# Hybrid recurrent and windowed-attention layer with feed-forward, prompt and sample tokens

A Trainium2 kernel in Tile, and a series of changes to it. Each change is traced through the code, then its result is given.

The kernel normalises 512 prompt and 32 sample tokens, projects them, runs windowed attention and a gated linear recurrence, and ends with a convolved feed-forward layer. Matrix operands are split into a high and a low float32r part, and three matmuls stand for one product. Each `step` after the first issues the matmuls of one weight column for one token half and then calls `tick`, which splits further weights, resumes the generators in `side` and runs deferred callbacks from `late`, `after` and `last`, while `mids` holds callbacks for a later point. Tiles come from tagged pools, among them 10 temps slots, 3 `psm` slots and 5 `psx` slots; the Trainium skill's page "PSUM — Partial Sum Buffer" gives 8 banks of 512 fp32 per partition, so these two pools use all of PSUM. `manual_schedule` keeps the code's order on the tensor engine throughout and on act, dve and pool during the mixer, and Tile adds the waits between engines from the recorded reads and writes.

## The inputs

The reference program's inputs, by name, type and shape:

~~~text
x_prompt: float32 [1, 512, 1024]
x_sample: float32 [8, 4, 1024]
state_lru_h: float32 [1, 8, 1024]
state_lru_conv: float32 [1, 8, 3, 1024]
cache_win_k: float32 [1, 8, 128, 2, 128]
cache_win_v: float32 [1, 8, 128, 2, 128]
state_ffn_conv: float32 [1, 8, 2, 8192]
norm_mix_pre: float32 [1, 1024]
norm_mix_post: float32 [1, 1024]
norm_ffn_pre: float32 [1, 1024]
norm_ffn_post: float32 [1, 1024]
w_in: float32 [1, 1024, 4608]
conv_lru_w: float32 [1, 4, 1024]
conv_lru_b: float32 [1, 1024]
lru_wr: float32 [1, 8, 128, 128]
lru_br: float32 [1, 1024]
lru_wi: float32 [1, 8, 128, 128]
lru_bi: float32 [1, 1024]
lru_lambda: float32 [1, 1024]
w_lru_o: float32 [1, 1024, 1024]
w_attn_o: float32 [1, 1024, 1024]
w_out: float32 [1, 1024, 1024]
attn_sink: float32 [1, 8]
rel_bias: float32 [32, 8]
w_up: float32 [1, 1024, 8192]
ffn_conv_w: float32 [1, 3, 8192]
ffn_conv_b: float32 [1, 8192]
w_down: float32 [1, 4096, 1024]
~~~

## The kernel

This version passes the check below. Parts that the changes do not touch are left out, as marked.

~~~python
import math
from contextlib import ExitStack
import numpy as np
import concourse.bass as bass
import concourse.tile as tile
from concourse import mybir
from concourse.masks import make_identity
from concourse._compat import with_exitstack
F32 = mybir.dt.float32
F32R = mybir.dt.float32r
AF = mybir.ActivationFunctionType
ALU = mybir.AluOpType
AX = mybir.AxisListType
P = 128
D = 1024
KD = D // P
SEQ = 512
DB = 8
DT = 4
NS = DB * DT
NT = SEQ + NS
HALF = ((0, 256), (256, NT))
HALF2 = ((0, 272), (272, NT))
HN = 272
BP = SEQ - HN
NH = 8
NKV = 2
HD = 128
WIN = 128
NBK = 32
DFF = 4096
FLAT = SEQ + 7 * DB
FLATU = SEQ + 6 * DB
NEG = -1.0e30
EPS = 1e-6
SCALE = HD ** -0.5
SKEY = 2 * WIN + NKV * NS
S_BUFS = 53
W_BUFS = 12
T_BUFS = 10
RAW_BUFS = 5
SLOT = 568
CH = 4
CHAIN = 10
AHEAD = 4
LOADS = 10
E_BUFS = 5
RG_APART = 0
APART = ()
DN_BUFS = 2
SUMS = (4, 3)
NORM_TICKS = (3.5, 1)
YS = (0.5, 0.5)
HP = 150
NSTART = (1, 0.5)
YA = (0.5, 0.5)
YB = (0.5, 0.5)
EARLY = 4
PLAIN = 6
FB = (1.0,)
LASTS = 4
HELD = 5
TY = 1
TX = 4
DNS = 5
LAST_PLACES = {29: ('p3', 'p1', 'a22'), 30: ('p3', 'p1', 'a22'), 31: ('p1', 'a22')}
FIRST = 5
ATTN = (8, 10, 12, 14, 16, 18, 20, 22, 24, 27, 30, 33, 36, 39, 42, 45)
SAMPLE = (41, 46)
WARM = 5
KEEP = 3
FILL = 1
TURNED = 8
GATES = (51, 53, 55, 57, 73, 74, 75, 76)
EXPS = (58, 59, 60, 61, 78, 79, 80, 81)
SCANS = (62, 63, 65, 67, 82, 83, 85, 86)
def _bucket(d):
    n = np.maximum(d, 0)
    nf = np.maximum(n, 1).astype(np.float32)
    large = 16 + (np.log(nf / np.float32(16)) / np.float32(math.log(8.0)) * np.float32(16)).astype(np.int32)
    return np.where(n < 16, n, np.minimum(large, NBK - 1))
def _shape_constants():
    t = np.arange(WIN)
    ohp = np.zeros((NBK, WIN), np.float32)
    ohp[_bucket(WIN - 1 - t), t] = 1.0
    ohs = np.zeros((DT, NBK, SKEY), np.float32)
    msk = np.full((2, DB // 2, NH, DT, SKEY), NEG, np.float32)
    for tq in range(DT):
        for kv in range(NKV):
            hs = slice(4 * kv, 4 * kv + 4)
            for j in range(WIN):
                dd = tq + WIN - j
                if 0 <= dd < WIN:
                    ohs[tq, _bucket(np.array(dd)), kv * WIN + j] = 1.0
                    msk[:, :, hs, tq, kv * WIN + j] = 0.0
            for b in range(DB):
                for tk in range(DT):
                    dd = tq - tk
                    if 0 <= dd < WIN:
                        col = 2 * WIN + kv * NS + b * DT + tk
                        ohs[tq, _bucket(np.array(dd)), col] = 1.0
                        msk[b // 4, b % 4, hs, tq, col] = 0.0
    hsel = np.zeros((NH, DB // 2, NH, DT), np.float32)
    for h in range(NH):
        hsel[h, :, h, :] = 1.0
    return {
        "c_ohp": ohp,
        "c_ohs": ohs.reshape(DT * NBK, SKEY),
        "c_msk": msk.reshape(2, P, SKEY),
        "c_hsel": hsel.reshape(NH, P),
    }
@with_exitstack
def hawk_step(ctx, tc, I, O):
    nc = tc.nc
    act, dve, pool, pe = nc.scalar, nc.vector, nc.gpsimd, nc.tensor
    keep = ctx.enter_context(tc.tile_pool(name="const", bufs=1))
    sp = ctx.enter_context(tc.tile_pool(name="slots", bufs=S_BUFS))
    wp = ctx.enter_context(tc.tile_pool(name="wsplit", bufs=W_BUFS))
    tp = ctx.enter_context(tc.tile_pool(name="temps", bufs=T_BUFS))
    rp = ctx.enter_context(tc.tile_pool(name="raw", bufs=RAW_BUFS))
    smp = ctx.enter_context(tc.tile_pool(name="small", bufs=4))
    psm = ctx.enter_context(tc.tile_pool(name="psm", bufs=3, space=bass.MemoryType.PSUM))
    psx = ctx.enter_context(tc.tile_pool(name="psx", bufs=5, space=bass.MemoryType.PSUM))
    drp = ctx.enter_context(tc.tile_pool(name="scratch", bufs=1, space=bass.MemoryType.DRAM))
    ctx.enter_context(tc.manual_schedule(engines={pe.engine}))
    mixer = ExitStack()
    cp = mixer.enter_context(tc.tile_pool(name="mixer_const", bufs=1))
    mixer.enter_context(tc.manual_schedule(engines={act.engine, dve.engine, pool.engine}))
    def S(name, dt=F32):
        return sp.tile([P, SLOT], dt, tag="s", name=name)
    def T(name, dt=F32):
        return tp.tile([P, FLAT + 4], dt, tag="t", name=name)
    def RAW(name):
        return rp.tile([P, D], F32, tag="raw", name=name)
    def PM(name):
        return psm.tile([P, 512], F32, tag="mm", name=name)
    def PX(name):
        return psx.tile([P, 512], F32, tag="aux", name=name)
    def SM(name, shape, tag="sm"):
        return smp.tile(shape, F32, tag=tag, name=name)
    def f32(ap):
        return ap.bitcast(F32)
    def mm(out, l, r, start, stop):
        pe.matmul(out, l, r, start=start, stop=stop)
    def sub(out, a, b):
        dve.tensor_tensor(out=out, in0=a, in1=b, op=ALU.subtract)
    def mul(out, a, b):
        dve.tensor_tensor(out=out, in0=a, in1=b, op=ALU.mult)
    def add(out, a, b):
        dve.tensor_tensor(out=out, in0=a, in1=b, op=ALU.add)
    def stt(out, a, s_, b, op0, op1):
        dve.scalar_tensor_tensor(out=out, in0=a, scalar=s_, in1=b, op0=op0, op1=op1)
    side, now, serial, late, last, mids, after = [], [0], [0], [], [], [], []
    def start_at(t, gen):
        serial[0] += 1
        side.append([t, serial[0], gen])
    def sides():
        for e in sorted((e for e in side if e[0] <= now[0]), key=lambda e: e[:2]):
            try:
                e[0] = now[0] + (next(e[2]) or 1)
            except StopIteration:
                side.remove(e)
    def tick(target=0, dt=1):
        now[0] += dt
        todo = late[:]
        late.clear()
        split = [wsplit_hi(u) for u in wclaim(target)]
        parts_ = [sides, lambda: [f() for f in todo]]
        for f in parts_ if now[0] < TURNED else parts_[::-1]:
            f()
        for f in after:
            f()
        after.clear()
        for u in split:
            wsplit_lo(*u)
        for f in last:
            f()
        last.clear()
    def flush():
        while side or late:
            tick()
    ones = keep.tile([P, P], F32, name="ones")
    pool.memset(ones, 1.0)
    ident = keep.tile([P, P], F32, name="ident")
    make_identity(nc, ident)
    epst = keep.tile([P, 1], F32, name="epst")
    pool.memset(epst, EPS)
# ... lines 188 to 206 left out
    def wname(i):
        return "_".join(str(z) for z in order[i])
    def wload(i):
        key = order[i]
        raw = wraw[i] = rp.tile([P, KD, P], F32, tag="raw", name="raw_" + wname(i))
        if key[0] == "wg":
            for z, nme in enumerate(("lru_wr", "lru_wi")):
                nc.sync.dma_start(out=raw[:, 4 * z:4 * z + 4, :],
                                  in_=I[nme][0, 4 * key[1]:4 * key[1] + 4].rearrange("n c d -> c n d"))
        else:
            nc.sync.dma_start(out=raw, in_=wsrc(key))
    def wclaim(target):
        target = min(target, 2 * len(order))
        for i in range(len(wraw), min(len(order), (target + 1) // 2 + 2)):
            if target:
                wload(i)
        got = list(range(wnext[0], target))
        wnext[0] = max(wnext[0], target)
        return got
    def wsplit_hi(un, eng=None):
        i, u = un // 2, un % 2
        hl = []
        for x in "hl":
            if order[i] in in_slots:
                t_ = S(f"w{x}{u}_{wname(i)}", F32R)[:, 0:512]
                t_ = t_.rearrange("p (k n) -> p k n", k=4)
            else:
                t_ = wp.tile([P, 4, P], F32R, tag="w", name=f"w{x}{u}_{wname(i)}")
            hl.append(t_)
        raw = wraw[i][:, 4 * u:4 * u + 4, :]
        if eng is None:
            act.activation(hl[0], raw, AF.Copy)
        else:
            eng.tensor_copy(hl[0], raw)
        wunits[un] = hl
        return raw, hl
    def wsplit_lo(raw, hl, eng=None):
        (eng or dve).tensor_tensor(out=hl[1], in0=raw, in1=f32(hl[0]), op=ALU.subtract)
    def upto(key, a, look):
        return 2 * (wpos[key] + look) + a + 1
    class Full:
        def __init__(self, name, half=HALF):
            self.name, self.half, self.t = name, half, {}
        def alloc(self, k):
            new = S if k or self.name not in APART else (lambda nm, dt: cp.tile([P, SLOT], dt, name=nm))
            self.t[k] = (new(f"{self.name}H{k}", F32R), new(f"{self.name}L{k}", F32R))
            return self.t[k]
        def get(self, k, a, j):
            lo, hi = self.half[a]
            return self.t[k][j][:, lo:hi]
    class Pairs:
        half = HALF2
        def __init__(self, name):
            self.name, self.t = name, {}
        def get(self, k, a, j):
            if (k // 2, a) not in self.t:
                self.t[k // 2, a] = [S(f"{self.name}{x}{k // 2}_{a}", F32R) for x in "HL"]
            return self.t[k // 2, a][j][:, (k % 2) * HN:(k % 2 + 1) * HN]
# ... lines 265 to 275 left out
    def mmhalf(ps, key, X, a, ks=range(KD)):
        n = X.half[a][1] - X.half[a][0]
        for k in ks:
# ... lines 279 to 282 left out
            mm(ps[:, :n], wl, xh, False, k == KD - 1)
    def step(key, X, a, done, target=None, look=2, quick=False):
        first_ = key == order[0] and a == 0
        ps = first_ps if first_ else PM("pm" + "_".join(str(z) for z in key) + f"_{a}")
        if first_:
            pass
        elif quick:
            mmhalf(ps, key, X, a, range(4))
            now[0] += 0.5
            sides()
            mmhalf(ps, key, X, a, range(4, 8))
            done(a, ps)
        elif len(wunits) <= 2 * FIRST and a == 0 and key in order[1:3]:
            mmhalf_low_last(ps, key, X, a)
        else:
            mmhalf(ps, key, X, a)
        tick(upto(key, a, look) if target is None else target, 0.5 if quick else 1)
        if first_:
            after.append(lambda: mids.insert(1, lambda: done(a, ps)))
        elif not quick:
            (last if len(wunits) <= 2 * FIRST and a == 0 else late).append(lambda: done(a, ps))
    xp = I["x_prompt"][0]
    xs = I["x_sample"].rearrange("b t d -> (b t) d")
    TOK = [(i * P, P, xp[i * P:(i + 1) * P, :]) for i in range(4)] + [(SEQ, NS, xs)]
    rows_a = cp.tile([32, P], F32, name="rows_a")
    act.dma_start(out=rows_a[0:8, :], in_=I["norm_mix_pre"].rearrange("o (k p) -> (o k) p", p=P))
    warm = keep.tile([P, 1], F32, name="warm")
    act.activation(warm, epst, AF.Sqrt)
    xt = {}
    def xload(i, halves=(0, 1)):
        t0, n, src = TOK[i]
        for z in halves:
            xt[i, z] = S(f"x{i}_{z}")
            nc.sync.dma_start(out=xt[i, z][:n, 0:512], in_=src[:, 512 * z:512 * z + 512])
    raw0 = wraw[0] = rp.tile([P, KD, P], F32, tag="raw", name="raw_" + wname(0))
    for z in range(2):
        xload(0, (z,))
        xload(1, (z,))
        nc.sync.dma_start(out=raw0[:, 4 * z:4 * z + 4, :], in_=wsrc(order[0])[:, 4 * z:4 * z + 4, :])
    wload(1)
    relx = cp.tile([NBK, NH], F32, name="relx")
    nc.sync.dma_start(out=relx, in_=I["rel_bias"])
    ohp = T("ohp")[:NBK, 0:WIN]
    nc.sync.dma_start(out=ohp, in_=I["c_ohp"])
    xload(2)
    wload(2)
    xload(3)
    xload(4)
    wload(3)
    wload(4)
    for r, nme in ((8, "norm_mix_post"), (16, "norm_ffn_pre"), (24, "norm_ffn_post")):
        nc.sync.dma_start(out=rows_a[r:r + 8, :], in_=I[nme].rearrange("o (k p) -> (o k) p", p=P))
    pv = keep.tile([P, 96], F32, name="pv")
    pw = PM("ps_warm")
    ps0 = PX("ps_rows_a0")
    def dummy(z):
        mm(pw[:, (z % 4) * P:(z % 4 + 1) * P], ones, ones, True, True)
    for z in range(WARM):
        dummy(z)
    pe.transpose(ps0[:, 0:8], rows_a[0:8, :], ident[0:8, 0:8])
    for z in range(KEEP):
        dummy(z)
    G_PRE, G_POST, G_FPRE, G_FPOST, C_W, C_B, C_BR, C_BI, C_LAM = 0, 8, 16, 24, 32, 64, 72, 80, 88
    def newton_rstd(r, v, s_, sq):
        act.activation(s_, sq, AF.Sqrt, scale=1.0 / D, bias=epst)
        dve.tensor_scalar(v, sq, 1.0 / D, EPS, ALU.mult, ALU.add)
        dve.reciprocal(r, s_)
        mul(s_, r, r)
        stt(s_, s_, -0.5, v, ALU.mult, ALU.mult)
        stt(r, s_, 1.5, r, ALU.add, ALU.mult)
# ... lines 353 to 355 left out
    ss = cp.tile([P, 4, 5], F32, name="ss")
    dve.memset(ss, 1.0)
    def xsquare(i, z, on_act):
        n = TOK[i][1]
        j_, x_, o_ = T(f"jk{i}_{z}")[:n, 0:512], xt[i, z][:n, 0:512], ss[:n, z, i:i + 1]
        if on_act:
            act.activation(j_, x_, AF.Square, accum_out=o_)
        else:
            dve.scalar_tensor_tensor(out=j_, in0=x_, scalar=1.0, in1=x_, op0=ALU.mult, op1=ALU.mult, accum_out=o_)
    def xsquares(i):
        xsquare(i, 0, True)
        xsquare(i, 1, False)
    def xrstd(lo, hi):
        c = slice(lo, hi)
        add(ss[:, 0, c], ss[:, 0, c], ss[:, 1, c])
        newton_rstd(ss[:, 1, c], ss[:, 3, c], ss[:, 2, c], ss[:, 0, c])
    def xtile(i, k):
        n = TOK[i][1]
        return xt[i, k // 4][:n, (k % 4) * P:(k % 4 + 1) * P]
    def hsplit(k, a, ps):
        g = pv[:, G_PRE + k:G_PRE + k + 1]
        act.activation(h.get(k, a, 0), ps, AF.Copy, scale=g)
        stt(h.get(k, a, 1), ps, g, f32(h.get(k, a, 0)), ALU.mult, ALU.subtract)
    xsquare(0, 0, True)
    xsquare(1, 0, False)
    act.copy(pv[:, 0:8], ps0[:, 0:8])
    u0, u1 = wclaim(2)
    first_ps = PM("pm_first")
    def first_mm(k, i0, i1, start=False, stop=False):
        mm(first_ps[:, :256], wunits[k // 4][i0][:, k % 4, :], h.get(k, 0, i1), start, stop)
    ps_ta = []
    def turn_a(z):
        for kk in (2 * z, 2 * z + 1):
            ps_ta.append(PX(f"ps_ta{kk}"))
            for q in range(4):
                pe.transpose(ps_ta[-1][:, q * P:(q + 1) * P], xtile(q % 2, 2 * kk + q // 2), ident)
    def first_low(z):
        for k in range(4 * z, 4 * z + 4):
            first_mm(k, 1, 0, stop=k == KD - 1)
    turn_a(0)
    for z in range(FILL):
        dummy(z)
    ks = (0, 2, 1, 3, 4, 6, 5, 7)
    for q, k in enumerate(ks):
# ... lines 400 to 404 left out
        first_mm(k, 0, 0, start=q == 0)
        if q not in (0, 4):
            first_mm(ks[q - 1], 0, 1)
        if q == 3:
# ... lines 409 to 412 left out
    first_low(1)
    xsquare(1, 1, False)
    xn = [S(f"xn{k}") for k in range(KD)]
    xdram = drp.tile([KD, P, NT], F32, name="xdram")
    tb = []
    def keep_a(k):
        act.copy(xn[k][:, 0:256], ps_ta[k // 2][:, k % 2 * 256:k % 2 * 256 + 256])
    def keep_b(k, ps):
        (dve.tensor_copy if k % 4 > 1 else act.copy)(xn[k][:, 256:NT], ps[:, :288])
    def put_away():
        for k in range(KD):
            pool.dma_start(out=xdram[k], in_=xn[k][:, 0:NT])
            yield
    rep = cp.tile([P, NT], F32, name="rep")
    rq = cp.tile([P, 4], F32, name="rq")
    def turn_b(ks):
        for k in ks:
            ps = PX(f"ps_tb{k}")
            for i in (2, 3, 4):
                t0, n, _ = TOK[i]
                pe.transpose(ps[:, t0 - 256:t0 - 256 + n], xtile(i, k), ident[:n, :n])
            tb.append(ps)
            last.append(lambda k=k, ps=ps: hsplit(k, 1, ps[:, :288]))
        last.extend(lambda k=k, ps=tb[k]: keep_b(k, ps) for k in ks)
    ps_ohp = []
    def roots(i0, i1):
        dg = T(f"dg_{i0}")
        t0 = TOK[i0][0]
        spans = [(TOK[i][0] - t0, TOK[i][1], i) for i in range(i0, i1)]
        n = spans[-1][0] + spans[-1][1]
        last.append(lambda: xrstd(i0, i1))
        for o, w, i in spans:
            last.append(lambda o=o, w=w, i=i: dve.tensor_scalar(dg[:, o:o + w], ident[:, :w], ss[:, 1, i:i + 1], None,
                                                                ALU.mult))
        yield
        def spread_roots():
            ps = PX(f"ps_rep{i0}")
            mm(ps[:, 0:n], ones, dg[:, 0:n], True, True)
            if not i0:
                mm(ps[:NH, 256:256 + WIN], relx, ohp, True, True)
                ps_ohp.append(ps)
            act.copy(rep[:, t0:t0 + n], ps[:, 0:n])
        if i0:
            spread_roots()
        else:
            mids.insert(0, spread_roots)
    def norms():
        xsquare(0, 1, True)
        yield from roots(0, 2)
        yield
        last.extend(lambda k=k: keep_a(k) for k in range(6))
        last.append(lambda: xsquares(2))
        yield
        turn_b(range(4))
        last.extend(lambda k=k: keep_a(k) for k in (6, 7))
        yield
        turn_b(range(4, KD))
        last.extend(lambda i=i: xsquares(i) for i in (3, 4))
        yield
        yield from roots(2, 5)
        dve.tensor_scalar(rq, ss[:, 1, 0:4], SCALE, None, ALU.mult)
    rows_b = cp.tile([64, P], F32, name="rows_b")
    nc.sync.dma_start(out=rows_b[0:32, :], in_=I["conv_lru_w"].rearrange("o t (k p) -> (o t k) p", p=P))
    for r, nme in ((32, "conv_lru_b"), (40, "lru_br"), (48, "lru_bi"), (56, "lru_lambda")):
        nc.sync.dma_start(out=rows_b[r:r + 8, :], in_=I[nme].rearrange("o (k p) -> (o k) p", p=P))
    fv = keep.tile([P, 256], F32, name="fv")
    rows_f = cp.tile([P, 2, P], F32, name="rows_f")
# ... lines 480 to 483 left out
    cc = cp.tile([P, 8], F32, name="cc")
    cneg = cp.tile([P, 8], F32, name="cneg")
    la = cp.tile([P, 8], F32, name="la")
    lz = cp.tile([P, 8], F32, name="lz")
    lz2 = cp.tile([P, 8], F32, name="lz2")
# ... lines 489 to 493 left out
    stT = cp.tile([P, KD, 32], F32, name="stT")
    def params():
        ps = PX("ps_rows")
        pe.transpose(ps[:, 0:32], rows_a[:, :], ident[:32, :32])
        pe.transpose(ps[:, 32:96], rows_b[:, :], ident[:64, :64])
        pe.transpose(ps[:, 128:256], rows_f[:, 0, :], ident)
        pe.transpose(ps[:, 256:384], rows_f[:, 1, :], ident)
        px = PX("ps_st")
        for k in range(KD):
            pe.transpose(px[:, k * 32:(k + 1) * 32], st_rows[k // 4][:32, (k % 4) * P:(k % 4 + 1) * P], ident[:32, :32])
        yield
        dve.tensor_copy(pv[:, 8:96], ps[:, 8:96])
# ... lines 506 to 509 left out
        act.activation(la, lam, AF.Abs)
        act.activation(la, la, AF.Exp, scale=-1.0)
        dve.tensor_scalar(lz, la, 2.0, None, ALU.add)
        dve.reciprocal(lz, lz)
        yield
# ... lines 515 to 518 left out
        for n in (13, 11, 9, 7, 5, 3, 1):
            pmul(cc, cc, lz2)
            pool.tensor_scalar(cc, cc, 1.0 / n, None, ALU.add)
        pmul(cc, cc, lz)
        pool.tensor_scalar(la, lam, -1.0, 0.0, ALU.mult, ALU.max)
        pool.tensor_scalar(cc, cc, 2.0, None, ALU.mult)
        pool.tensor_tensor(out=cc, in0=cc, in1=la, op=ALU.add)
        pool.tensor_scalar(cneg, cc, -8.0, None, ALU.mult)
        pool.tensor_scalar(cc, cc, 8.0, None, ALU.mult)
        yield
    sinkb = cp.tile([P, NH], F32, name="sinkb")
    nc.sync.dma_start(out=sinkb, in_=I["attn_sink"].partition_broadcast(P))
    sink8 = cp.tile([NH, 1], F32, name="sink8")
    nc.sync.dma_start(out=sink8, in_=I["attn_sink"].rearrange("o h -> h o"))
    hsel = cp.tile([NH, P], F32, name="hsel")
    nc.sync.dma_start(out=hsel, in_=I["c_hsel"])
    sinkr = cp.tile([P, 1], F32, name="sinkr")
    lt = cp.tile([P, DB // 2, NH, DT], F32, name="lt")
    pool.memset(lt, 0.0)
    rel4 = cp.tile([P, NH], F32, name="rel4")
    for t in range(DT):
        nc.sync.dma_start(out=rel4[32 * t:32 * t + 32, :], in_=I["rel_bias"])
    biasS = cp.tile([P, 2, SKEY], F32, name="biasS")
    rscr = drp.tile([NH, 3 * WIN], F32, name="rscr")
    rrep = [drp.tile([2, P, 3 * WIN], F32, name=f"rrep{hp}") for hp in range(4)]
    btab = {}
    rvec = T("rvec")[:NH, 0:3 * WIN]
    def attn_tables():
        pool.memset(rvec, NEG)
        yield
        mids.append(lambda: dve.tensor_copy(rvec[:, WIN:2 * WIN], ps_ohp[0][:NH, 256:256 + WIN]))
        mids.append(lambda: pool.dma_start(out=rscr, in_=rvec))
        yield
    def sample_tables():
        for t in range(DT):
            for b in range(DB // 2):
                pool.tensor_copy(lt[32 * t:32 * t + 32, b, :, t], rel4[32 * t:32 * t + 32, :])
        ohs = T("ohs")[:, 0:SKEY]
        nc.sync.dma_start(out=ohs, in_=I["c_ohs"])
        mk = []
        for g in range(2):
            m_ = T(f"mk{g}")[:, 0:SKEY]
            nc.sync.dma_start(out=m_, in_=I["c_msk"][g])
            mk.append(m_)
        yield 2
        ps = PX("ps_bs")
        mm(ps[:, 0:SKEY], lt.rearrange("p b h t -> p (b h t)"), ohs, True, True)
        mm(ps[:, 384:385], hsel, sink8, True, True)
        yield
        dve.tensor_copy(sinkr, ps[:, 384:385])
        for g in range(2):
            add(biasS[:, g, :], ps[:, 0:SKEY], mk[g])
        yield
    def load_rep(hp):
        r = rscr[2 * hp:2 * hp + 2, :]
        pool.dma_start(out=rrep[hp], in_=bass.AP(r.tensor, r.offset, [[3 * WIN, 2], [0, P], [1, 3 * WIN]]))
    def load_btab(hp):
        bt = S(f"btab{hp}")[:, 0:512].rearrange("p (h j) -> p h j", h=2)
        src = rrep[hp][:, :, :]
        a = bass.AP(src.tensor, src.offset + WIN - 1, [[3 * WIN - 1, P], [3 * WIN * P, 2], [1, 2 * WIN]])
        pool.dma_start(out=bt, in_=a)
        btab[hp] = bt
    def cache_shift():
        for src, dst in (("cache_win_k", "s_win_k"), ("cache_win_v", "s_win_v")):
            act.dma_start(out=O[dst][0, :, 0:WIN - DT, :, :].rearrange("b j k d -> b (j k d)"),
                           in_=I[src][0, :, DT:WIN, :, :].rearrange("b j k d -> b (j k d)"))
        yield
    qs = cp.tile([P, DB, NH, DT], F32, name="qs")
    kn = cp.tile([P, NKV, NS], F32, name="kn")
    vn = cp.tile([P, NKV, NS], F32, name="vn")
    Q, K, V, A = Full("q"), Full("k"), Full("v"), Full("a")
    def split_ps(X, k, a, ps, extra=()):
        n = HALF[a][1] - HALF[a][0]
        act.activation(X.get(k, a, 0), ps[:, :n], AF.Copy)
        for dst, src in extra:
            act.copy(dst, src)
        sub(X.get(k, a, 1), ps[:, :n], f32(X.get(k, a, 0)))
    def scaled(dst, ps, a):
        lo, hi = HALF[a]
        mul(dst, ps[:, :hi - lo], rep[:, lo:hi])
    def q_done(hd, a, ps):
        if a == 0:
            Q.alloc(hd)
            split_ps(Q, hd, a, ps)
        else:
            split_ps(Q, hd, a, ps, [(qs[:, :, hd, :], ps[:, 256:288].rearrange("p (b t) -> p b t", b=DB))])
# ... lines 605 to 612 left out
    def k_done(kv, a, ps):
        t = T(f"ks{kv}_{a}")
        scaled(t[:, 0:HALF[a][1] - HALF[a][0]], ps, a)
        if a == 0:
            K.alloc(kv)
            last.append(lambda: split_ps(K, kv, a, t))
        else:
            kt = SM(f"klast{kv}", [P, P])
            last.append(lambda: split_ps(K, kv, a, t, [(kn[:, kv, :], t[:, 256:288]), (kt, t[:, 128:256])]))
            start_at(now[0] + 2, k_out(kv, kt))
    vtmp = {}
    def v_tok(kv, v):
        px = PX(f"pv{kv}")
        for n in range(4):
            pe.transpose(px[:, n * P:(n + 1) * P], v[:, n * P:(n + 1) * P], ident)
        yield
        vh, vl = V.alloc(kv)
        act.activation(vh[:, 0:512], px, AF.Copy)
        sub(vl[:, 0:512], px, f32(vh[:, 0:512]))
        vo = SM(f"vout{kv}", [P, P])
# ... lines 633 to 635 left out
    def v_done(kv, a, ps):
# ... lines 637 to 641 left out
        if a == 1:
            act.copy(vn[:, kv, :], v[:, SEQ:NT])
            start_at(now[0] + 1, v_tok(kv, v))
    def softmax_a(s3, nh, sink, nm):
        st = SM("st_" + nm, [P, 6, 2], "st")
        mx, ng, sm, dn, ex = (st[:, z, :nh] for z in range(5))
        dve.tensor_reduce(mx, s3, AX.X, ALU.max)
        dve.tensor_tensor(out=mx, in0=mx, in1=sink, op=ALU.max)
        dve.tensor_scalar(ng, mx, -1.0, None, ALU.mult)
        sub(dn, sink, mx)
        for j in range(nh):
            act.activation(s3[:, j, :], s3[:, j, :], AF.Exp, bias=ng[:, j:j + 1], accum_out=sm[:, j:j + 1])
        act.activation(ex, dn, AF.Exp)
        return sm, ex
    def softmax_b(s3, nh, sm, ex):
        add(sm, sm, ex)
        dve.reciprocal(sm, sm)
        for j in range(nh):
            after.append(lambda j=j: act.activation(s3[:, j, :], s3[:, j, :], AF.Copy, scale=sm[:, j:j + 1]))
    def scale_qs():
        r = rep[:, SEQ:NT].rearrange("p (b t) -> p b t", b=DB)
        for hd in range(NH):
            mul(qs[:, :, hd, :], qs[:, :, hd, :], r)
        yield
    pvps = {}
    def attn_unit(hp, n):
        kv, np_ = hp // 2, n // 2
        nk = 1 if n == 0 else 2
        w = nk * P
        k0 = (n + 1) * P - w
        kh, kl = (K.t[kv][j][:, k0:k0 + w] for j in range(2))
        ps = PX(f"psc{hp}_{n}")
        for j in range(2):
            qh, ql = (Q.t[2 * hp + j][z][:, n * P:(n + 1) * P] for z in range(2))
            o = ps[:, j * w:(j + 1) * w]
            mm(o, qh, kh, True, False)
            mm(o, ql, kh, False, False)
            mm(o, qh, kl, False, True)
        yield
        s = T(f"s{hp}_{n}")
        s3 = s[:, 0:2 * w].rearrange("p (h j) -> p h j", h=2)
        stt(s3, ps[:, 0:2 * w].rearrange("p (h j) -> p h j", h=2), rq[:, n:n + 1], btab[hp][:, :, 2 * WIN - w:2 * WIN],
            ALU.mult, ALU.add)
        se = softmax_a(s3, 2, sinkb[:, 2 * hp:2 * hp + 2], f"{hp}_{n}")
        yield
        softmax_b(s3, 2, *se)
        yield
        pt = PX(f"pt{hp}_{n}")
        for ch in range(nk):
            for j in range(2):
                pe.transpose(pt[:, (2 * ch + j) * P:(2 * ch + j + 1) * P], s3[:, j, ch * P:(ch + 1) * P], ident)
        yield
        tH, tL = T(f"tH{hp}_{n}", F32R), T(f"tL{hp}_{n}", F32R)
        act.activation(tH[:, 0:2 * w], pt[:, 0:2 * w], AF.Copy)
        sub(tL[:, 0:2 * w], pt[:, 0:2 * w], f32(tH[:, 0:2 * w]))
        yield
# ... lines 698 to 718 left out
    vnt = cp.tile([NKV * NS, HD], F32, name="vnt")
# ... lines 720 to 732 left out
    def sample_attn(g):
# ... lines 734 to 769 left out
        pe.transpose(px[:, 0:P], s[:, 0:P], ident)
        pe.transpose(px[:, P:2 * P], s[:, P:2 * P], ident)
        pe.transpose(px[:64, 2 * P:3 * P], s[:, 2 * P:SKEY], ident)
        yield
        pt = T(f"spt{g}")
        dve.tensor_copy(pt[:, 0:2 * P], px[:, 0:2 * P])
        dve.tensor_copy(pt[:64, 2 * P:3 * P], px[:64, 2 * P:3 * P])
        po = PX(f"pso{g}")
        mm(po[:, 0:HD], pt[:64, 2 * P:3 * P], vnt, True, False)
        for kv in range(NKV):
            for b in range(4):
# ... lines 781 to 786 left out
        px = PX(f"psot{g}")
        pe.transpose(px[:, 0:P], so, ident)
        yield
        ov = px[:, 0:P].rearrange("p (b h t) -> p b h t", b=4, h=NH)
        for hd in range(NH):
            oh, ol = (A.t[hd][z][:, SEQ + 16 * g:SEQ + 16 * g + 16].rearrange("p (b t) -> p b t", b=4)
                      for z in range(2))
            act.activation(oh, ov[:, :, hd, :], AF.Copy)
            sub(ol, ov[:, :, hd, :], f32(oh))
    stage = cp.tile([P, KD, 36], F32, name="stage")
    L = Full("l", HALF2)
    xrt, xc, rg, lt_t = {}, {}, {}, {}
    def xr_done(c, a, ps):
# ... lines 800 to 802 left out
            pool.tensor_copy(xr[:, SEQ + 3:SEQ + 3 + 7 * DB].rearrange("p (b i) -> p b i", b=DB)[:, :, 0:3],
                             stT[:, c, 0:24].rearrange("p (b i) -> p b i", b=DB))
            scaled(xr[:, 3:259], ps, 0)
            return
        xr = xrt[c]
        smpv = xr[:, SEQ + 3:SEQ + 3 + 7 * DB].rearrange("p (b i) -> p b i", b=DB)
        mul(xr[:, 259:515], ps[:, 0:256], rep[:, 256:512])
        mul(smpv[:, :, 3:7], ps[:, 256:288].rearrange("p (b t) -> p b t", b=DB),
            rep[:, SEQ:NT].rearrange("p (b t) -> p b t", b=DB))
        xc[c] = S(f"xc{c}")
        act.activation(xc[c][:, 0:FLAT], xr[:, 0:FLAT], AF.Identity, bias=pv[:, C_B + c:C_B + c + 1],
                       scale=pv[:, C_W + c:C_W + c + 1])
        after.append(lambda: xr_taps(c))
    def xr_taps(c):
        xr = xrt[c]
        smpv = xr[:, SEQ + 3:SEQ + 3 + 7 * DB].rearrange("p (b i) -> p b i", b=DB)
        for t in range(1, 4):
            wv = pv[:, C_W + 8 * t + c:C_W + 8 * t + c + 1]
            stt(xc[c][:, 0:FLAT], xr[:, t:t + FLAT], wv, xc[c][:, 0:FLAT], ALU.mult, ALU.add)
        pool.tensor_copy(stage[:, c, 0:3], xr[:, SEQ:SEQ + 3])
        pool.tensor_copy(stage[:, c, 3:27].rearrange("p (b i) -> p b i", b=DB), smpv[:, :, 4:7])
    def gates(c):
        xH, xL = T(f"xcH{c}", F32R), T(f"xcL{c}", F32R)
        act.activation(xH[:, 0:FLAT], xc[c][:, 0:FLAT], AF.Copy)
        sub(xL[:, 0:FLAT], xc[c][:, 0:FLAT], f32(xH[:, 0:FLAT]))
        rg[c] = cp.tile([P, SLOT], F32, name=f"rg{c}") if c < RG_APART else S(f"rg{c}")
        yield
        pss = []
        for z in range(2):
            wh, wl = (wunits[2 * wpos["wg", c // 4] + z][j][:, c % 4, :] for j in range(2))
            for a in range(2):
                f0 = slice(a * (FLAT // 2), (a + 1) * (FLAT // 2))
                ps = PX(f"pg{z}{a}_{c}")
                o = ps[:, :FLAT // 2]
                mm(o, wh, xH[:, f0], True, False)
                mm(o, wh, xL[:, f0], False, False)
                mm(o, wl, xH[:, f0], False, True)
                pss.append(ps)
        yield
        ig = T(f"ig{c}")
        for z, bcol, dst in ((0, C_BR, rg[c]), (1, C_BI, ig)):
            for a in range(2):
                f0 = slice(a * (FLAT // 2), (a + 1) * (FLAT // 2))
                act.activation(dst[:, f0], pss[2 * z + a][:, :FLAT // 2], AF.Sigmoid, bias=pv[:, bcol + c:bcol + c + 1])
        yield
        mul(xc[c][:, 0:FLAT], ig[:, 0:FLAT], xc[c][:, 0:FLAT])
    def lru_exp(c):
        r = rg[c][:, 0:FLAT]
        t1 = lt_t[c] = T(f"lt{c}")[:, 0:FLAT]
        act.activation(r_t := T(f"th{c}")[:, 0:FLAT], r, AF.Tanh, scale=cc[:, c:c + 1])
        act.activation(r, r, AF.Exp, scale=cneg[:, c:c + 1])
        a2 = t1
        pool.tensor_tensor(out=a2, in0=r, in1=r, op=ALU.mult)
        yield
        stt(t1, a2, 1.0, r_t, ALU.add, ALU.mult)
        dve.tensor_scalar(t1, t1, 0.0, None, ALU.max)
        pool.memset(t1[:, 0:1], 1.0)
    def lru_scan(c):
# ... lines 861 to 872 left out
        oh, ol = (x[:, SEQ:NT].rearrange("p (b t) -> p b t", b=DB) for x in (lh, ll))
        act.activation(lh[:, 0:SEQ], hs[:, 0:SEQ], AF.Copy)
        act.activation(oh, hv[:, :, 0:4], AF.Copy)
        sub(ll[:, 0:SEQ], hs[:, 0:SEQ], f32(lh[:, 0:SEQ]))
        sub(ol, hv[:, :, 0:4], f32(oh))
        pool.tensor_copy(stage[:, c, 27:28], hs[:, SEQ - 1:SEQ])
        pool.tensor_copy(stage[:, c, 28:36], hv[:, :, 3])
    def lru_states():
        o_t = rp.tile([36, D], F32, tag="raw", name="lru_rows")
        for hf in range(2):
            px = PX(f"plr{hf}")
            for j in range(4):
                pe.transpose(px[:36, j * P:(j + 1) * P], stage[:, 4 * hf + j, :], ident)
            yield
            dve.tensor_copy(o_t[:, hf * 512:(hf + 1) * 512], px[:36, :])
# ... lines 888 to 892 left out
    def once(f, *args):
        f(*args)
        yield
# ... lines 896 to 917 left out
    def in_done(c):
        f, z = handlers[c]
        return lambda a, ps: f(z, a, ps)
# ... lines 921 to 931 left out
    def gate_done(dst, c, name, raw):
        def f(a, ps):
            lo, hi = HALF[a]
            if a == 0:
                dst[c] = S(f"{name}{c}")
            scaled(dst[c][:, lo:hi], ps, a)
            if a == 1 and not raw:
                start_at(now[0] + 1, once(gate_later, dst, c))
        return f
    def gate_later(dst, c):
        act.activation(dst[c][:, 0:NT], dst[c][:, 0:NT], AF.Sigmoid)
# ... lines 943 to 948 left out
    def ao_done(c):
        def f(a, ps):
            lo, hi = HALF[a]
            mul(sg[c][:, lo:hi], sg[c][:, lo:hi], ps[:, :hi - lo])
        return f
# ... lines 954 to 964 left out
    def x_again():
        for k in range(KD):
            nc.sync.dma_start(out=x1[k][:, 0:NT], in_=xdram[k])
        yield
    start_at(now[0] + 3, x_again())
    M = Pairs("m")
    def lo_done(c):
        def f(a, ps):
            lo, hi = HALF2[a]
            g = gl[c][:, lo:hi]
            mul(g, g, ps[:, :hi - lo])
            pool.tensor_tensor(out=g, in0=g, in1=sg[c][:, lo:hi], op=ALU.add)
            def split_m():
                act.activation(M.get(c, a, 0), g, AF.Copy)
                sub(M.get(c, a, 1), g, f32(M.get(c, a, 0)))
            late.append(split_m)
# ... lines 981 to 984 left out
    mixer.close()
    def stats(acc, nch, nm, more=None):
        ps = PX("pst_" + nm)
        for z in range(nch):
# ... lines 989 to 995 left out
    def diag(r, n, nm):
        dg = T("dg_" + nm)
        for z in range((n + P - 1) // P):
            w = min(P, n - z * P)
            dve.tensor_scalar(dg[:, z * P:z * P + w], ident[:, :w], r[:, z:z + 1], None, ALU.mult)
        return dg
    def spread(dg, n, nm):
        rep = PX("rep_" + nm)
        mm(rep[:, :n], ones, dg[:, :n], True, True)
        return rep
# ... lines 1006 to 1014 left out
    fp = ctx.enter_context(tc.tile_pool(name="ffn", bufs=1))
    pd = ctx.enter_context(tc.tile_pool(name="rawdn", bufs=DN_BUFS))
    trans = ExitStack()
    npool = trans.enter_context(tc.tile_pool(name="norm2", bufs=1))
    parts = {}
    def part_pool(which):
        if not parts:
            trans.close()
            parts["e"] = ctx.enter_context(tc.tile_pool(name="parts", bufs=E_BUFS))
            parts["p"] = ctx.enter_context(tc.tile_pool(name="psums", bufs=2))
        return parts[which]
    def EP(name):
        return part_pool("e").tile([P, HN], F32, tag="e", name=name)
    B = {}
    def operand(nm, k, j):
        if (nm, k // 2) not in B:
            B[nm, k // 2] = [S(f"{nm}{x}{k // 2}", F32R) for x in "HL"]
        return B[nm, k // 2][j][:, (k % 2) * HN:(k % 2 + 1) * HN]
    def operand2(nm, k2, j):
        operand(nm, 2 * k2, j)
        return B[nm, k2][j][:, 0:2 * HN]
    h2f, mt = {}, [S(f"mt{c}") for c in range(8)]
    x1d = drp.tile([KD, P, NT], F32, name="x1d")
    def h2_half0(c):
        if c // 2 not in h2f:
            h2f[c // 2] = S(f"h2f{c // 2}")
        return h2f[c // 2][:, (c % 2) * HN:(c % 2 + 1) * HN]
    def norm_chain(a, acc):
# ... lines 1043 to 1054 left out
            def x1_(c):
                return x1[c][:, lo:hi]
# ... lines 1057 to 1085 left out
        with tc.high_priority(offset=HP):
            rep = spread(dg, n, f"f{a}")
            def normed(c, dst):
                stt(dst, x1[c][:, lo:hi], pv[:, G_FPRE + c:G_FPRE + c + 1], rep[:, :n], ALU.mult, ALU.mult)
            def first(k2):
                return h2f[k2][:, 0:2 * HN]
# ... lines 1092 to 1102 left out
            def second(k2):
                return n2[k2]
            def high(nm, src):
                for k in range(2):
                    act.activation(operand2(nm, k, 0), src(k), AF.Copy)
            def low(nm, src):
                for k in range(2):
                    sub(operand2(nm, k, 1), src(k), f32(operand2(nm, k, 0)))
            for k2 in range(5):
                if k2 < 4:
                    n2[k2] = npool.tile([P, 2 * HN], F32, name=f"h2t{k2}")
# ... lines 1114 to 1144 left out
    def out_done(c, acc):
        def f(a, ps):
            lo, hi = HALF2[a]
            n = hi - lo
            act.activation(mt[c][:, lo:hi], ps[:, :n], AF.Copy)
            sq_sum(acc, mt[c][:, lo:hi], n, c == 0, f"wo{a}_{c}")
        return f
    QL = 32 // CH - 1
    XOF = {"a11": "b11", "a12": "b21", "p2": "t2", "p3": "t3", "p1": "t1", "p4": "b22", "a22": "t4"}
    ENDS = ("a11", "a12", "p2", "p3", "p1", "a22", "p4")
# ... lines 1155 to 1192 left out
    def load(key):
# ... lines 1194 to 1196 left out
        if key[0] == "dn":
# ... lines 1198 to 1200 left out
            else:
                raws[key] = raw = pd.tile([P, CH, P], F32, tag="d", name=nm)
# ... lines 1203 to 1208 left out
        else:
            raws[key] = raw = rp.tile([P, KD, P], F32, tag="raw", name=nm)
# ... lines 1211 to 1230 left out
    def sums(p_, part):
        w = {nm: source(("s", p_, nm)) for nm in ("p1", "p2", "p4", "a22")}
        if part == 0:
            raws["p3", p_] = part_pool("p").tile([P, 4, P], F32, tag="p", name=f"p3_{p_}")
# ... lines 1235 to 1239 left out
    def do_high(key):
        src, hl = source(key), []
        for x in "hl":
# ... lines 1243 to 1245 left out
            else:
                t_ = wp.tile([P, 4, P], F32R, tag="w", name=nm)
# ... lines 1248 to 1250 left out
    def do_low(key):
        hl, src = usplit[key]
        sub(hl[1], src, f32(hl[0]))
        usplit[key] = hl
# ... lines 1255 to 1257 left out
        def upto_(z, m, f):
            while used[z] < min(m, len(units)):
                f(units[used[z]])
                used[z] += 1
# ... lines 1262 to 1270 left out
    def consumed(k=1, lag=1, limit=10 ** 6):
        at[0] += k
        ahead(min(at[0] + AHEAD + more[0], limit), lag)
# ... lines 1274 to 1280 left out
    sfT = fp.tile([P, KD, 16, 8], F32, name="sfT")
    stage_p = fp.tile([P, KD, 2, 8], F32, name="stage_p")
# ... lines 1283 to 1292 left out
    def round_(dt=0.5):
        tick(0, dt)
# ... lines 1295 to 1302 left out
    def utile(j):
        ut[j] = u = T(f"u{j}")
        dve.memset(u[:, 0:2], 0.0)
        return u
    def samples(u):
        return u[:, SEQ + 2:SEQ + 2 + 6 * DB].rearrange("p (b i) -> p b i", b=DB)
    def halves2(u, x):
        return ((u[:, 2 + HN:2 + SEQ], x[:, 0:BP]),
                (samples(u)[:, :, 2:6], x[:, BP:HN].rearrange("p (b t) -> p b t", b=DB)))
# ... lines 1312 to 1327 left out
    F = Full("f")
# ... lines 1329 to 1344 left out
    def later(k, f, *args):
        todo.setdefault(turn[0] + k, []).append(lambda: f(*args))
    def result(f, *args):
        todo.setdefault(turn[0] + 1, []).insert(0, lambda: f(*args))
# ... lines 1349 to 1356 left out
    def kept(j):
        p_ = j % 32
        if p_ not in ec:
            ec[p_] = S(f"ec{p_}")
        return ec[p_][:, j // 32 * HN:(j // 32 + 1) * HN]
# ... lines 1362 to 1396 left out
        def taken(nm_):
            e[nm_] = EP(f"{nm_}_{p_}")
            act.copy(e[nm_], z)
        def u4_c22():
            taken("u4")
            ug = utile(jg)
            for o, y in zip(halves2(ug, ps["y"]), halves2(ug, e["u4"])):
                sub(o[0], o[1], y[1])
        def c11():
            add(utile(jv)[:, 2:2 + HN], e["e1"], z)
# ... lines 1407 to 1414 left out
        def c21():
            sub(ut[jg][:, 2:2 + HN], z, e["u2"])
            states(jv if p_ < 31 else jg)
# ... lines 1418 to 1442 left out
    def down_done(q, c):
        def f(a, ps):
            lo, hi = HALF[a]
            if q == 0:
                if a == 0:
                    ft[c] = S(f"ft{c}")
                act.activation(ft[c][:, lo:hi], ps[:, :hi - lo], AF.Copy)
            else:
                add(ft[c][:, lo:hi], ft[c][:, lo:hi], ps[:, :hi - lo])
        return f
# ... lines 1453 to 1540 left out
        def f(a, ps):
            lo, hi = HALF[a]
            n = hi - lo
            f_ = ft[c][:, lo:hi]
            add(f_, f_, ps[:, :n])
            if c < 7:
                sq_sum(acc, f_, n, c == 0, f"ft{a}_{c}")
            else:
                sq_sum(sq7, f_, n, True, "")
# ... lines 1550 to 1601 left out
    def ends_square(z, o):
        act.activation(T(f"jke{z}")[:, 0:256], o, AF.Square, accum_out=ssq[:, 1, 1 + z:2 + z])
    def ends_gain(z, o):
        mul(fgs[1, 1][:, 256 * z:256 * z + 256], o, gpost[:, 512 + 256 * z:768 + 256 * z])
    def tokens_out(i, r, z):
        o = xtok[i, z][:, 0:512]
        stt(o, fgs[i, z], r, o, ALU.mult, ALU.add)
        return lambda: nc.sync.dma_start(out=yp[i * P:(i + 1) * P, z * 512:(z + 1) * 512], in_=o)
# ... lines 1610 to 1661 left out
_INS = ["x_prompt", "x_sample", "state_lru_h", "state_lru_conv", "cache_win_k", "cache_win_v", "state_ffn_conv",
# ... lines 1663 to 1665 left out
_OUTS = [("y_p", (1, 512, 1024)), ("y_s", (8, 4, 1024)), ("p_lru_h", (1, 1, 1024)), ("p_lru_conv", (1, 1, 3, 1024)),
# ... lines 1667 to 1669 left out
def kernel(**inputs):
# ... lines 1671 to 1674 left out
    for name in _INS:
        a = np.ascontiguousarray(inputs[name])
        arrays[f"in_{name}_dram"] = a
        I[name] = nc.dram_tensor(f"in_{name}_dram", a.shape, mybir.dt.from_np(a.dtype), kind="ExternalInput").ap()
    for name, a in _shape_constants().items():
        arrays[f"in_{name}_dram"] = a
        I[name] = nc.dram_tensor(f"in_{name}_dram", a.shape, mybir.dt.from_np(a.dtype), kind="ExternalInput").ap()
    for i, (name, shape) in enumerate(_OUTS):
        O[name] = nc.dram_tensor(f"out_{i}_dram", shape, F32, kind="ExternalOutput").ap()
# ... lines 1684 to 1688 left out
~~~

## The check

Each version is built for the chip and then run in the instruction-level simulator with its race detector on. The run must end, and the outputs must be finite and agree with the reference within bounds. A version can fail by a data race (a PSUM bank conflict among them), a semaphore race, a deadlock, NaN or inf, wrong values, a read of memory that it has not written, or a refusal by the build. The simulator fills memory that was never written with NaN and refuses most reads of bytes that still belong to an earlier tile. Tile gives a tile its slot at its first write; tiles of one tag take their slots in the order in which the code first writes them, while other ready work may be reordered; a deadlock over slots is found when the kernel is built.

## Change 1, to the kernel above

~~~diff
--- before.py
+++ after.py
@@ -69,7 +69,7 @@
 SAMPLE = (41, 46)
 WARM = 5
 KEEP = 3
-FILL = 1
+FILL = 2
 TURNED = 8
 GATES = (51, 53, 55, 57, 73, 74, 75, 76)
 EXPS = (58, 59, 60, 61, 78, 79, 80, 81)
@@ -459,9 +459,9 @@
     def norms():
         xsquare(0, 1, True)
         yield from roots(0, 2)
+        last.append(lambda: xsquares(2))
         yield
         last.extend(lambda k=k: keep_a(k) for k in range(6))
-        last.append(lambda: xsquares(2))
         yield
         turn_b(range(4))
         last.extend(lambda k=k: keep_a(k) for k in (6, 7))
@@ -657,7 +657,7 @@
         add(sm, sm, ex)
         dve.reciprocal(sm, sm)
         for j in range(nh):
-            after.append(lambda j=j: act.activation(s3[:, j, :], s3[:, j, :], AF.Copy, scale=sm[:, j:j + 1]))
+            dve.tensor_scalar(s3[:, j, :], s3[:, j, :], sm[:, j:j + 1], None, ALU.mult)
     def scale_qs():
         r = rep[:, SEQ:NT].rearrange("p (b t) -> p b t", b=DB)
         for hd in range(NH):
@@ -812,7 +812,7 @@
         xc[c] = S(f"xc{c}")
         act.activation(xc[c][:, 0:FLAT], xr[:, 0:FLAT], AF.Identity, bias=pv[:, C_B + c:C_B + c + 1],
                        scale=pv[:, C_W + c:C_W + c + 1])
-        after.append(lambda: xr_taps(c))
+        late.append(lambda: xr_taps(c))
     def xr_taps(c):
         xr = xrt[c]
         smpv = xr[:, SEQ + 3:SEQ + 3 + 7 * DB].rearrange("p (b i) -> p b i", b=DB)
@@ -844,7 +844,6 @@
             for a in range(2):
                 f0 = slice(a * (FLAT // 2), (a + 1) * (FLAT // 2))
                 act.activation(dst[:, f0], pss[2 * z + a][:, :FLAT // 2], AF.Sigmoid, bias=pv[:, bcol + c:bcol + c + 1])
-        yield
         mul(xc[c][:, 0:FLAT], ig[:, 0:FLAT], xc[c][:, 0:FLAT])
     def lru_exp(c):
         r = rg[c][:, 0:FLAT]
~~~

The change sets FILL to 2, queues xsquares(2) earlier, scales the softmax rows on dve at once, moves xr_taps from after to late, and drops the yield before the last multiply of gates. Two things are to be checked: whether xr_taps(c) has updated xc[c] before gates(c) reads it, and whether the multiply by ig can sit directly behind its Sigmoids without dve and act waiting on each other.

`xr_done(c, 1, ps)` creates `xc[c]` in the todo of some tick. In the kernel above xr_taps ran from after, behind that tick's sides, so its gates(c) first resumes in a later tick; in the same tick it would split `xc[c]` without the three taps. Now `late.append(lambda: xr_taps(c))` puts the taps into the next tick's todo. `GATES` begins at 51, beyond `TURNED = 8`, so todo precedes sides there, and the taps are issued before the earliest possible gates(c).

The four Sigmoids fill `rg[c]` and `ig` in halves of 284 columns, 568 in all, before `mul(xc[c][:, 0:FLAT], ig[:, 0:FLAT], xc[c][:, 0:FLAT])`. They need the `pss` matmuls, which need `xH` and `xL` from two resumes earlier. Nothing on that chain reads the product, so dve waits for act, and no step of that chain waits for the multiply. No tile is added, and `ig` is released sooner.

In softmax_b the dve scaling follows `dve.reciprocal(sm, sm)` and the Exps of the resume before, and the transposes come a resume later.

Verdict: it passes the check.

Result: the version passed the check.

## Change 2, to the kernel above

~~~diff
--- before.py
+++ after.py
@@ -69,7 +69,7 @@
 SAMPLE = (41, 46)
 WARM = 5
 KEEP = 3
-FILL = 1
+FILL = 2
 TURNED = 8
 GATES = (51, 53, 55, 57, 73, 74, 75, 76)
 EXPS = (58, 59, 60, 61, 78, 79, 80, 81)
@@ -165,9 +165,9 @@
         todo = late[:]
         late.clear()
         split = [wsplit_hi(u) for u in wclaim(target)]
-        parts_ = [sides, lambda: [f() for f in todo]]
-        for f in parts_ if now[0] < TURNED else parts_[::-1]:
+        for f in todo:
             f()
+        sides()
         for f in after:
             f()
         after.clear()
@@ -459,9 +459,9 @@
     def norms():
         xsquare(0, 1, True)
         yield from roots(0, 2)
+        last.append(lambda: xsquares(2))
         yield
         last.extend(lambda k=k: keep_a(k) for k in range(6))
-        last.append(lambda: xsquares(2))
         yield
         turn_b(range(4))
         last.extend(lambda k=k: keep_a(k) for k in (6, 7))
~~~

The change sets FILL to 2, queues xsquares(2) ahead of the first six keep_a copies, and makes every tick run the todo callbacks before sides, with no switch at TURNED. Two things are to be checked: whether each span of rep is written before a done callback reads it in the early ticks, and whether the new order of first writes to T and PX tiles leaves no circular slot wait.

norms takes seven resumes, one per tick. The fifth puts the last `hsplit(k, 1, ps[:, :288])` calls into last, the sixth queues `xrstd` and `dg_2`, and the seventh issues `act.copy(rep[:, t0:t0 + n], ps[:, 0:n])` with t0 = 256 and n = 288. That is the only write of columns 256 to 543 of `rep`; the earlier copy covers 0 to 255.

The `a == 0` halves under `FIRST = 5` span the first five ticks. The first `a == 1` step ticks with the sixth resume, and late carries its done into the todo of the seventh, where `now[0]` is 7. Below `TURNED = 8` the kernel resumed sides first. The diff runs `for f in todo:` first, so the done of any column but a q column reads `rep` inside `HALF[1]` = (256, 544) before any write of it is issued, and Tile has nothing to wait for.

As to slots, no printed done claims a `psx` tile there and the rep spread claims `psx` alone, so swapping them closes no circle. The multiply takes unwritten bytes, which the simulator fills with NaN.

Verdict: it reads memory that it has not written, or goes out of bounds.

Result: the version read memory that it had not written, or went out of bounds.

~~~text
RuntimeError: Attempt to read data for sbuf tensor rep_256 (id: 61) accessed memory that's uninitialized
~~~

## Change 3, to the kernel above

~~~diff
--- before.py
+++ after.py
@@ -69,7 +69,7 @@
 SAMPLE = (41, 46)
 WARM = 5
 KEEP = 3
-FILL = 1
+FILL = 2
 TURNED = 8
 GATES = (51, 53, 55, 57, 73, 74, 75, 76)
 EXPS = (58, 59, 60, 61, 78, 79, 80, 81)
@@ -445,23 +445,15 @@
             last.append(lambda o=o, w=w, i=i: dve.tensor_scalar(dg[:, o:o + w], ident[:, :w], ss[:, 1, i:i + 1], None,
                                                                 ALU.mult))
         yield
-        def spread_roots():
-            ps = PX(f"ps_rep{i0}")
-            mm(ps[:, 0:n], ones, dg[:, 0:n], True, True)
-            if not i0:
-                mm(ps[:NH, 256:256 + WIN], relx, ohp, True, True)
-                ps_ohp.append(ps)
-            act.copy(rep[:, t0:t0 + n], ps[:, 0:n])
-        if i0:
-            spread_roots()
-        else:
-            mids.insert(0, spread_roots)
+        ps = PX(f"ps_rep{i0}")
+        mm(ps[:, 0:n], ones, dg[:, 0:n], True, True)
+        act.copy(rep[:, t0:t0 + n], ps[:, 0:n])
     def norms():
-        xsquare(0, 1, True)
+        last.append(lambda: xsquare(0, 1, True))
         yield from roots(0, 2)
+        last.append(lambda: xsquares(2))
         yield
         last.extend(lambda k=k: keep_a(k) for k in range(6))
-        last.append(lambda: xsquares(2))
         yield
         turn_b(range(4))
         last.extend(lambda k=k: keep_a(k) for k in (6, 7))
@@ -542,12 +534,14 @@
     rscr = drp.tile([NH, 3 * WIN], F32, name="rscr")
     rrep = [drp.tile([2, P, 3 * WIN], F32, name=f"rrep{hp}") for hp in range(4)]
     btab = {}
-    rvec = T("rvec")[:NH, 0:3 * WIN]
     def attn_tables():
+        ps = PX("ps_ohp")
+        mm(ps[:NH, 0:WIN], relx, ohp, True, True)
+        rvec = T("rvec")[:NH, 0:3 * WIN]
         pool.memset(rvec, NEG)
         yield
-        mids.append(lambda: dve.tensor_copy(rvec[:, WIN:2 * WIN], ps_ohp[0][:NH, 256:256 + WIN]))
-        mids.append(lambda: pool.dma_start(out=rscr, in_=rvec))
+        dve.tensor_copy(rvec[:, WIN:2 * WIN], ps[:NH, 0:WIN])
+        pool.dma_start(out=rscr, in_=rvec)
         yield
     def sample_tables():
         for t in range(DT):
~~~

The change sets FILL to 2, queues xsquare(0, 1) and xsquares(2) through last, issues the ps_rep matmul and rep copy directly in roots, and gives attn_tables its own ps_ohp matmul and rvec. Two things are to be checked: whether ss and dg_0 are complete when the ps_rep0 matmul consumes them, and whether ohp and ps_ohp can hold their temps and psx slots without a circular wait.

In one resume norms queues in last `xsquare(0, 1, True)`, then `xrstd(i0, i1)`, then two `dg` scalings of 128 columns. The list runs front to back, so the Square that fills `ss[:n, 1, 0:1]` is issued before the add that reads it; the other three sums of token tiles 0 and 1 are issued before the steps. The next resume issues `mm(ps[:, 0:n], ones, dg[:, 0:n], True, True)` with n = 256, behind both writes, and Tile makes it wait for them.

`ohp` is one of nine temps tiles up to there (`rvec`, `dg_0`, six `jk`) against 10 slots. In `psx`, `ps_ta0` to `ps_ta3` hold four of five until `keep_a`; `ps_ohp` and `ps_rep0` share the fifth. The reader of `ps_ohp` is now `dve.tensor_copy(rvec[:, WIN:2 * WIN], ps[:NH, 0:WIN])`, issued inside sides and not from mids. Ahead of it on dve stand `xrstd` and the `dg` scalings, which read no `rep`; the done of the first column, still placed in mids, comes later. So the copy frees the slot, `ps_rep0` takes it, and the copy into `rep` frees it again.

Verdict: it passes the check.

Result: the version passed the check.

## Change 4, to the kernel above

~~~diff
--- before.py
+++ after.py
@@ -69,7 +69,7 @@
 SAMPLE = (41, 46)
 WARM = 5
 KEEP = 3
-FILL = 1
+FILL = 2
 TURNED = 8
 GATES = (51, 53, 55, 57, 73, 74, 75, 76)
 EXPS = (58, 59, 60, 61, 78, 79, 80, 81)
@@ -459,9 +459,9 @@
     def norms():
         xsquare(0, 1, True)
         yield from roots(0, 2)
+        last.append(lambda: xsquares(2))
         yield
         last.extend(lambda k=k: keep_a(k) for k in range(6))
-        last.append(lambda: xsquares(2))
         yield
         turn_b(range(4))
         last.extend(lambda k=k: keep_a(k) for k in (6, 7))
@@ -844,7 +844,6 @@
             for a in range(2):
                 f0 = slice(a * (FLAT // 2), (a + 1) * (FLAT // 2))
                 act.activation(dst[:, f0], pss[2 * z + a][:, :FLAT // 2], AF.Sigmoid, bias=pv[:, bcol + c:bcol + c + 1])
-        yield
         mul(xc[c][:, 0:FLAT], ig[:, 0:FLAT], xc[c][:, 0:FLAT])
     def lru_exp(c):
         r = rg[c][:, 0:FLAT]
~~~

The change sets FILL to 2, queues xsquares(2) ahead of the first six keep_a copies, and removes the yield between the Sigmoids of gates and its final multiply into xc[c]. Two things are to be checked: whether that multiply reads complete ig and xc[c] without dve and act waiting on each other, and whether xsquares(2) can take its jk temps slots at its new position without a circular wait.

The Sigmoids of gates write `rg[c]` and `ig` as two halves of 284 columns each, all 568 of `FLAT`, and are issued just above `mul(xc[c][:, 0:FLAT], ig[:, 0:FLAT], xc[c][:, 0:FLAT])`. `xc[c]` was complete two resumes earlier, when `xH` and `xL` were split from it. The Sigmoids wait for the `pss` matmuls, and these for `xH` and `xL`; none reads the product. So dve waits for act, and act for work issued earlier. With starts 73 to 76, one tick holds one `ig` and two pairs of `xH` and `xL`, five of 10 temps slots, so `ig` needs no slot that dve would free behind the multiply.

`xsquares(2)` claims two `jk` tiles. Written up to there are `ohp`, `rvec`, `dg_0` and the four `jk` tiles of token tiles 0 and 1: seven, and with the two new ones nine of `T_BUFS = 10`. No `jk` tile has a reader, so each is released after its own write. Its sums land in column 2 of `ss`, behind `dve.memset(ss, 1.0)`, while `xrstd` of the first group touches columns 0 and 1 only.

Verdict: it passes the check.

Result: the version passed the check.
